# A change to a kernel

A Trainium2 kernel in Tile. Each change is traced through the code before it is run; then its result is given, and at the end why.

## The inputs

From the reference program:

~~~python
D_MODEL = 2048
BATCH = 1
SEQ = 256
DEPTH = 2
HEAD_DIM = 128
MIX_WIDTH = D_MODEL
GDN_HEADS = MIX_WIDTH // (2 * HEAD_DIM)
GDN_WIDTH = GDN_HEADS * HEAD_DIM
LRU_WIDTH = MIX_WIDTH - GDN_WIDTH
LRU_BLOCK = HEAD_DIM
LRU_BLOCKS = LRU_WIDTH // LRU_BLOCK
FOX_HEADS = MIX_WIDTH // (2 * HEAD_DIM)
FOX_WIDTH = FOX_HEADS * HEAD_DIM
MOBA_HEADS = (MIX_WIDTH - FOX_WIDTH) // HEAD_DIM
MOBA_WIDTH = MOBA_HEADS * HEAD_DIM
CONV_WIDTH = 4
GDN_CHUNK = 64
LRU_C = 8.0
FOX_Q_BLOCK = 128
MOBA_BLOCK = 256
MOBA_TOPK = 3
MOBA_Q_CHUNK = 16
ROPE_THETA = 500000.0
ROPE_DIM = HEAD_DIM // 4
D_FF = ((8 * D_MODEL + 3 * 256 - 1) // (3 * 256)) * 256
NORM_EPS = 1e-6
N_EVEN = (DEPTH + 1) // 2
N_ODD = DEPTH // 2
AB_SIZES = (GDN_WIDTH, GDN_WIDTH, GDN_WIDTH, GDN_WIDTH, GDN_HEADS, GDN_HEADS, LRU_WIDTH, LRU_WIDTH)
AB_IN = 4 * GDN_WIDTH + 2 * GDN_HEADS + 2 * LRU_WIDTH
CD_SIZES = (FOX_WIDTH, FOX_WIDTH, FOX_WIDTH, FOX_HEADS, MOBA_WIDTH, MOBA_WIDTH, MOBA_WIDTH)
~~~

The reference program's inputs, by name, type and shape:

~~~text
x: float32 [1, 256, 2048]
ab_norm: float32 [1, 2048]
ab_w_in: float32 [1, 2048, 6160]
ab_conv_qkv: float32 [1, 4, 3072]
ab_a_log: float32 [1, 8]
ab_dt_bias: float32 [1, 8]
ab_out_norm: float32 [1, 128]
ab_lru_conv_w: float32 [1, 4, 1024]
ab_lru_conv_b: float32 [1, 1024]
ab_lru_wa: float32 [1, 8, 128, 128]
ab_lru_ba: float32 [1, 1024]
ab_lru_wx: float32 [1, 8, 128, 128]
ab_lru_bx: float32 [1, 1024]
ab_lru_lambda: float32 [1, 1024]
ab_w_out: float32 [1, 2048, 2048]
cd_norm: float32 [1, 2048]
cd_w_in: float32 [1, 2048, 6152]
cd_f_bias: float32 [1, 8]
cd_w_out: float32 [1, 2048, 2048]
ffn_norm: float32 [2, 2048]
ffn_w_gate: float32 [2, 2048, 5632]
ffn_w_up: float32 [2, 2048, 5632]
ffn_w_down: float32 [2, 5632, 2048]
final_norm: float32 [2048]
~~~

## The kernel

This version passes the check below. Parts that the changes do not touch are left out, as marked.

~~~python
import concourse.bass as bass
from concourse import mybir
from concourse.mybir import dt
F32, F32R, I32 = dt.float32, dt.float32r, dt.int32
AF = mybir.ActivationFunctionType
ALU = mybir.AluOpType
AX = mybir.AxisListType
PSUM = bass.MemoryType.PSUM
D = 2048
T = 256
NK = D // 128
NH = 8
FF = 5632
NJ = FF // 128
NB = FF // 512
EPS = 1e-6
SCALE = 128 ** -0.5
_COLS = [("n0", 16), ("n1", 16), ("n2", 16), ("n3", 16), ("cq", 96), ("cl", 32), ("clb", 8),
         ("lba", 8), ("lbx", 8), ("lam", 8), ("on", 1), ("alog", 8), ("dtb", 8), ("fb", 8)]
COL, _o = {}, 0
for _n, _w in _COLS:
    COL[_n] = (_o, _o + _w)
    _o += _w
NCOL = _o
_TABS = [("ident", 128), ("e16", 16), ("e8", 8), ("ones", 128), ("vm", 128), ("u", 128), ("mz", 128), ("mpos", 128),
# ... lines 26 to 30 left out
NTAB = _o
NTAB0 = 280
class Phase:
    def tile(self, *a, **k):
        return self.pool.tile(*a, **k)
def body(tc, A, out):
    nc = tc.nc
    PE, S, V, G = nc.tensor, nc.scalar, nc.vector, nc.gpsimd
    from contextlib import ExitStack
    es = ExitStack()
    pool = lambda name, bufs, **kw: es.enter_context(tc.tile_pool(name=name, bufs=bufs, **kw))
    cst = pool("cst", 1)
    res = pool("res", 1)
    wr = pool("wr", 3)
    wh = pool("wh", 4)
    wl = pool("wl", 3)
    acc = pool("acc", 4, space=PSUM)
    msp = pool("msp", 4, space=PSUM)
    mx, ogp, fp = Phase(), Phase(), Phase()
    loads, more, big, few = [0], [], ["t2", 4], [5]
    spot = {}
    def phase(mixer):
        st = ExitStack()
        sub = lambda name, bufs: st.enter_context(tc.tile_pool(name=name, bufs=bufs))
        ogp.pool = sub("og" if mixer else "hid", 3 if mixer else 1)
        fp.pool = ogp.pool if mixer else sub("fp", 1)
        mx.pool = sub("mx" if mixer else "fx", 1)
        more[:] = [] if mixer else [1]
        loads[0] = -12
        return st
    def ms(shape, name):
        return msp.tile(shape, F32, tag="ms", name=name)
    h = res.tile([128, 2, D], F32, name="h", tag="h", bufs=1)
    kept = pool("kept", 1, space=bass.MemoryType.DRAM).tile([128, 2, D], F32, name="kept")
    X = res.tile([128, NK, 2, T], F32R, name="X", tag="X")
    tab = cst.tile([128, NTAB], F32, name="tab")
    col = cst.tile([128, NCOL], F32, name="col")
# ... lines 68 to 72 left out
    for _ in range(4):
# ... lines 74 to 76 left out
    def rsqrt(y, x, tmp):
        V.tensor_scalar(out=tmp.bitcast(I32), in0=x.bitcast(I32), scalar1=1, scalar2=None, op0=ALU.logical_shift_right)
        V.tensor_scalar(out=y.bitcast(I32), in0=tmp.bitcast(I32), scalar1=-1, scalar2=0x5F3759DF,
                        op0=ALU.mult, op1=ALU.add)
        for _ in range(3):
            V.tensor_tensor(out=tmp, in0=y, in1=y, op=ALU.mult)
            V.scalar_tensor_tensor(out=tmp, in0=tmp, scalar=-0.5, in1=x, op0=ALU.mult, op1=ALU.mult)
            V.scalar_tensor_tensor(out=y, in0=tmp, scalar=1.5, in1=y, op0=ALU.add, op1=ALU.mult)
    def log1p_exp_negabs(y, x, n, name, u=None):
        small = dict(tag="sm", bufs=12) if n <= 16 else dict(tag="sl", bufs=3)
        z = mx.tile([128, n], F32, name=name + "_z", **small)
        z2 = mx.tile([128, n], F32, name=name + "_z2", **small)
        if u is None:
            u = mx.tile([128, n], F32, name=name + "_u", **small)
# ... lines 91 to 103 left out
    def start(gen, pace=2):
        if next(gen, tasks) is not tasks:
            tasks.append([count[0], gen, pace])
    def step(t):
        tasks.remove(t)
        if next(t[1], tasks) is not tasks:
            tasks.append([count[0], *t[1:]])
    def run(gen):
        while True:
            try:
                next(gen)
            except StopIteration as e:
                return e.value
    def need(what):
        while what not in done:
            step(tasks[0])
    def finish():
        while tasks:
            step(tasks[0])
    def tick():
        count[0] += 1
        n = 0
        odd = not more and count[0] % 2
        for t in list(tasks)[::turns[0]]:
            if count[0] - t[0] >= t[2] and n < (2 if more else 4) and not (odd and t[2] > 1):
                step(t)
                n += 1
    def load(src):
        loads[0] += 1
        if more and loads[0] > 0 and loads[0] % 7 in (1, 3, 5, 6):
            raw = mx.tile([128, 1024], F32, name="raw4", tag="raw4", bufs=4)
        else:
            raw = wr.tile([128, 1024], F32, name="raw")
        nc.sync.dma_start(raw, src)
        return raw
    def paired(w):
        return w.rearrange("p (k s r) -> p k r s", k=2, s=2)
    def by_two(x):
        return x.rearrange("p (s r) -> p r s", s=2)
    def in_turn(P):
        return P.rearrange("p (r s) -> p s r", s=2)
    def halves(x):
        return x.rearrange("p (s r) -> p s r", s=2)
    def split(raw):
        hi = wh.tile([128, 1024], F32R, name="whi")
        lo = wl.tile([128, 1024], F32R, name="wlo")
        S.copy(hi, raw)
        V.tensor_sub(lo, raw, hi.bitcast(F32))
        return hi, lo
    def unit(src):
        return split(load(src))
    def wstat(src, wide=False, mid=None, spare=False):
        n = 2 if wide else 1
        P = ms([128, n, T], "Pw") if spare else acc.tile([128, n, T], F32, name="Pw", tag="acc")
# ... lines 158 to 172 left out
    def first(src, n, w):
        m = T + n * 128
        xw = [h.rearrange("p a b -> p (a b)")] + [ogp.tile([128, 4 * D // 2], F32, name=f"xw{i}", tag="og") for i in range(3)]
        xw = [t[:, 0:4 * m].rearrange("p (k n) -> p k n", n=m) for t in xw]
        Ps = [acc.tile([128, T], F32, name="Pw", tag="acc") for _ in range(n)]
# ... lines 178 to 182 left out
        for u in range(NK // 2):
            hi = wh.tile([128, 1024], F32R, name="whi")
            lo = wl.tile([128, 1024], F32R, name="wlo")
# ... lines 186 to 210 left out
    def squares(sq):
# ... lines 212 to 220 left out
        P = ms([128, 2], "Prs")
# ... lines 222 to 224 left out
        dg = nrm["dg"] = mx.tile([128, 2, 128], F32, name="dg", tag="t1", bufs=few[0])
        for t in range(2):
            V.tensor_scalar_mul(dg[:, t], tb["ident"], nrm["rs"][:, t:t + 1])
    def scaled(P, name, scale=1.0, tag="t1", bufs=5):
        a = mx.tile([128, T], F32, name=name, tag=tag, bufs=bufs)
        S.copy(halves(a), in_turn(P[:, 1]))
        V.tensor_tensor(out=halves(a), in0=in_turn(P[:, 0]), in1=halves(a), op=ALU.add)
        if scale == 1.0:
            V.tensor_tensor(out=a, in0=a, in1=nrm["rb"], op=ALU.mult)
        else:
            V.scalar_tensor_tensor(out=a, in0=a, scalar=scale, in1=nrm["rb"], op0=ALU.mult, op1=ALU.mult)
        return a
    def xstat(xk, srcs, tail=0):
        Ps = [acc.tile([128, 512], F32, name=f"Px{t}", tag="acc") for t in range(2)]
        n = len(srcs) * 2
        held = []
        for u, src in enumerate(srcs):
# ... lines 242 to 260 left out
    ssp = res.tile([128, 2, 4], F32, name="ssp")
    nrm = {}
    def sumsq(g, *ts):
        for t in ts or range(2):
            j = (mx.tile([128, 1024], F32, name="junk", tag="a", bufs=1)[:, 0:512] if more else
                 mx.tile([128, 512], F32, name="junk", tag=big[0], bufs=big[1]))
            S.activation(j, h[:, t, g * 512:(g + 1) * 512], AF.Square, accum_out=ssp[:, t, g:g + 1])
    def to_x(g, w, late=False):
        if late:
            yield
        for kt in range(4 * g, 4 * g + 4):
            if kt % 4 and not late:
                yield
            P = ms([128, T], "Pt")
            for t in range(2):
                PE.transpose(P[:, t * 128:(t + 1) * 128], h[:, t, kt * 128:(kt + 1) * 128], tb["ident"])
            S.activation(X[:, kt, 0], P, AF.Copy, scale=w[:, kt:kt + 1])
            V.scalar_tensor_tensor(out=X[:, kt, 1], in0=P, scalar=w[:, kt:kt + 1], in1=X[:, kt, 0].bitcast(F32),
                                   op0=ALU.mult, op1=ALU.subtract)
    def rstd(P=None):
        x = mx.tile([128, 2], F32, name="rx", tag="sm", bufs=12)
        tmp = mx.tile([128, 2], F32, name="rt", tag="sm", bufs=12)
        rs = res.tile([128, 2], F32, name="rs", tag="rs", bufs=2)
        if P is None:
            V.tensor_reduce(out=x, in_=ssp, axis=AX.X, op=ALU.add)
            P = x
        V.tensor_scalar(out=x, in0=P, scalar1=1.0 / D, scalar2=EPS, op0=ALU.mult, op1=ALU.add)
        rsqrt(rs, x, tmp)
        nrm["rs"] = rs
    def rstd_rows():
        dg = nrm["dg"]
        P = ms([128, 2, 128], "Prb")
        for t in range(2):
            PE.matmul(P[:, t], tb["ones"], dg[:, t], start=True, stop=True)
        rb = res.tile([128, T], F32, name="rb", tag="rb", bufs=1)
        S.copy(rb, P.rearrange("p a b -> p (a b)"))
        nrm["rb"] = rb
    def summed(Y, p, last, w):
        def f():
            for t in range(2):
                for c in range(2):
                    hs = h[:, t, (2 * p + c) * 512:(2 * p + c + 1) * 512]
                    V.tensor_tensor(out=hs, in0=Y.F[t, c], in1=hs, op=ALU.add)
            for c in range(2):
                sumsq(2 * p + c)
        def turned(g):
            def f():
                start(to_x(g, w), 1)
                if g == 3:
                    finish()
            return f
        at = [(last.plain[1 + 3 * c], 0) for c in range(2)] if p == 0 else [(Y.plain[-1], 0)] * 2
        return [(Y.plain[-1], 0, f)] + [(*z, turned(2 * p + c)) for c, z in enumerate(at)]
    def norm_then(w):
        def f(g):
            sumsq(g)
            start(to_x(g, w, late=True))
            if g == 3:
                finish()
        return f
    def combine(f, r=None):
        c = (spot["cc4"]() if "cc4" in spot else
             mx.tile([128, 4, 2, 128], F32, name="cc4", **(dict(tag="a", bufs=1) if more else dict(tag="ha", bufs=2))))
        if r is None:
            r = fp.tile([128, 2, 4, 2, 128], F32R, name="comb", tag="comb", bufs=4)
# ... lines 326 to 334 left out
    def combine_x(x4, r=None):
        f = (spot["cf"]() if "cf" in spot else
             mx.tile([128, 4, T], F32, name="cf", **(dict(tag="de", bufs=1) if more else dict(tag="hb", bufs=2))))
        V.tensor_tensor(out=f, in0=x4[:, :, 0].bitcast(F32), in1=x4[:, :, 1].bitcast(F32), op=ALU.add)
        return run(combine([f[:, :, t * 128:(t + 1) * 128] for t in range(2)], r))
    class Step:
        def __init__(self, tag, load, use, ready=None, after=None, unit=None):
            self.tag, self.load, self.use, self.ready, self.after, self.unit = tag, load, use, ready, after, unit
            self.needs, self.free, self.place, self.sum = [], self, None, None
    class Mix:
        def __init__(self, src, x, comb, nd, pool, tag, first=False, places=None):
            self.places = places
            self.pool, self.tag, self.comb, self.ns = pool, tag, comb, len(comb)
            self.n = 2 * (nd - self.ns)
            self.F, self.left = {}, {}
            self.src, self.x = src, x
            sevens = [(self.seven_apart if places else self.seven)(m) for m in comb]
            self.early = [y[i] for i in range(4) for y in sevens]
            self.direct = [y[i] for i in range(4, 7) for y in sevens]
            self.plain = [self.simple(i, u, first) for m in range(nd) if m not in comb for u in (2 * m, 2 * m + 1) for i in range(2)]
            self.after = []
        def bank(self, t, i):
            if (t, i) not in self.F:
                self.F[t, i] = self.pool.tile([128, 512], F32, name=f"F{t}{i}", tag=self.tag)
                self.left[t, i] = [0, self.ns, self.ns + self.n + self.ns * (t * i == 0)]
            return self.F[t, i]
        def add(self, t, i, A, w):
            P = self.bank(t, i)
            z = self.left[t, i]
            hi, lo = (paired(v) for v in w)
            z[0] += 1
            skip = 0 < z[1] < z[0]
            for kk in range(2):
                xh, xl = A(kk)
                PE.matmul(P, xh, hi[:, kk], start=z[0] == 1 and kk == 0, stop=False, skip_group_check=skip)
                PE.matmul(P, xh, lo[:, kk], start=False, stop=False, skip_group_check=skip)
                PE.matmul(P, xl, hi[:, kk], start=False, stop=kk == 1 and z[0] in z[1:], skip_group_check=skip)
        def xs(self, k, t):
            return [self.x(k)[:, j, t * 128:(t + 1) * 128] for j in range(2)]
        def simple(self, i, u, first):
            b = {}
            def use(w, tt=(0, 1)):
                for t in tt:
                    self.add(t, i, lambda kk: self.xs(2 * u + kk, t), w)
            return Step("first" if first else "raw",
                        lambda raw: nc.sync.dma_start(raw, self.src(i, u)), use, unit=(i, use))
        def seven(self, m):
# ... lines 382 to 385 left out
            def get(name, i, u):
                def f(raw):
                    b[name] = raw
                    nc.sync.dma_start(raw, src(i, u))
                return f
            def first_sum():
                V.tensor_tensor(out=b["b11"], in0=b["b11"], in1=b["b12"], op=ALU.add)
                G.dma_start(b["b12"], src(1, 2 * m + 1), accum_op=ALU.add)
                return b["b11"]
            def second_sum():
                V.tensor_tensor(out=b["b11"], in0=b["b11"], in1=b["b22"], op=ALU.add)
                return b["b11"]
            def third_sum():
                G.dma_start(b["b11"], src(0, 2 * m + 1), accum_op=ALU.add)
            y = [Step("ha", get("b11", 0, 2 * m), lambda w: self.add(0, 0, q(0, 0), w)),
                 Step("hb", get("b12", 1, 2 * m), lambda w: self.add(0, 1, cx(0), w), first_sum),
                 Step("hc", get("b22", 1, 2 * m + 1), lambda w: self.add(1, 1, cx(2), w), second_sum, third_sum),
                 Step(None, None, lambda w: self.add(1, 0, cx(1), w), lambda: b["b12"]),
                 Step(None, None, lambda w: self.add(0, 1, cx(3), w), lambda: b["b22"]),
                 Step("raw", get("b21", 0, 2 * m + 1), lambda w: self.add(0, 0, q(1, 0), w)),
                 Step(None, None, lambda w: self.add(1, 0, q(1, 1), w), lambda: b["b11"])]
# ... lines 407 to 409 left out
        def seven_apart(self, m):
            b = {}
            cx = lambda i: lambda kk: [self.comb[m]()[:, j, i, kk] for j in range(2)]
            q = lambda j, t: lambda kk: self.xs(4 * m + 2 * j + kk, t)
            src, place = self.src, lambda tag: self.places(tag, m)
            def get(name, i, u):
                def f(raw):
                    b[name] = raw
                    nc.sync.dma_start(raw, src(i, u))
                return f
            def both(raw):
                get("b11", 0, 2 * m)(raw)
                get("b12", 1, 2 * m)(place("hb"))
            def first_sum():
                b["s"] = place("ha")
                V.tensor_tensor(out=b["s"], in0=b["b11"], in1=b["b12"], op=ALU.add)
                G.dma_start(b["b12"], src(1, 2 * m + 1), accum_op=ALU.add)
            def second_sum():
                V.tensor_tensor(out=b["s"], in0=b["s"], in1=b["b22"], op=ALU.add)
                return b["s"]
            def third_sum():
                G.dma_start(b["s"], src(0, 2 * m + 1), accum_op=ALU.add)
            y = [Step("raw", both, lambda w: self.add(0, 0, q(0, 0), w)),
                 Step(None, None, lambda w: self.add(0, 1, cx(0), w), lambda: b["s"]),
                 Step("hc", get("b22", 1, 2 * m + 1), lambda w: self.add(1, 1, cx(2), w), second_sum, third_sum),
                 Step(None, None, lambda w: self.add(1, 0, cx(1), w), lambda: b["b12"]),
                 Step(None, None, lambda w: self.add(0, 1, cx(3), w), lambda: b["b22"]),
                 Step("raw", get("b21", 0, 2 * m + 1), lambda w: self.add(0, 0, q(1, 0), w)),
                 Step(None, None, lambda w: self.add(1, 0, q(1, 1), w), lambda: b["s"])]
            y[2].needs, y[6].needs = [y[1]], [y[2]]
            y[0].sum, y[2].place = first_sum, lambda: place("hc")
            return y
        def middle(self):
            o = {}
            F = self.F
            def copy():
                o["d"] = spot["de"]() if "de" in spot else mx.tile([128, 2, 512], F32, name="de", tag="de", bufs=1)
                S.copy(o["d"][:, 0], F[0, 0])
            def sums():
                d, e = (o["d"][:, j] for j in range(2))
                V.tensor_tensor(out=d, in0=F[1, 1], in1=d, op=ALU.add)
                V.tensor_tensor(out=e, in0=F[0, 1], in1=d, op=ALU.subtract)
            def back():
                S.copy(F[0, 1], o["d"][:, 1])
            def last():
                d, e = (o["d"][:, j] for j in range(2))
                V.tensor_tensor(out=F[1, 1], in0=e, in1=F[1, 0], op=ALU.subtract)
                V.tensor_tensor(out=F[1, 0], in0=F[1, 0], in1=d, op=ALU.add)
            n = self.ns
            return [(self.early[n - 1], 1, copy), (self.early[3 * n - 1], 1, sums), (self.early[3 * n - 1], 2, back),
                    (self.early[4 * n - 1], 1, last)]
    def by_halves(last):
        held = []
        def use(y, i, f):
            def g(w):
                held.append((i, f, w))
                if len(held) == len(last):
                    for t in range(2):
                        for i1, f1, w1 in sorted(held, key=lambda z: z[0]):
                            f1(w1, (t,))
            return g
        for y in last:
            y.use = use(y, *y.unit)
    def held_order(blocks, held=3):
        order = []
        for Y in blocks:
            by_halves(Y.plain[-held:])
            d, body = list(Y.direct), list(Y.plain)
            order += Y.early
            many = 2 if Y.ns < 3 else 5
            while d or body:
                order += d[:many] + body[:1]
                d, body = d[many:], body[1:]
        return order
    def stream(order, puts, guard=None, wide=2, small=0, tight=None, besides=()):
        at = [0, 0, 0]
        where = {id(y): k for k, y in enumerate(order)}
        g = None
        other = lambda tag, k: spot[tag](k) if tag in spot else fp.tile([128, 1024], F32R, name=tag, tag=tag, bufs=2)
        slots, turn = {}, [0]
        bufs = dict(wr=3, raw=wide, rawb=1, ha=2, hb=2, hc=2)
        sums = [k for k, y in enumerate(order) if y.sum]
        def loads_to(n, must=False):
            while at[2] < min(n, len(order)):
# ... lines 494 to 497 left out
                elif y.tag:
                    extra = y.tag == "raw" and turn[0] % 5 in ((1, 3) if wide == 2 else (1,))
                    if y.tag == "raw" and turn[0] % 5 == 3 and at[2] in besides:
                        extra, y.tag = True, "rawb"
                    tag = y.tag if extra or y.tag in bufs and y.tag != "raw" else "wr"
                    q = slots.setdefault(tag, [])
                    if len(q) == bufs[tag]:
                        k = where[id(q[0])]
                        if k >= at[1]:
                            if not must:
                                return
                            low(k)
                        q.pop(0)
                    q.append(y.free)
                    turn[0] += y.tag in ("raw", "rawb")
                    y.raw = (wr.tile([128, 1024], F32, name="raw") if tag == "wr" else
                             spot[tag](at[2]) if tag in spot else
                             mx.tile([128, 1024], F32, name=tag, tag=tag, bufs=bufs[tag]))
                    y.load(y.raw)
                at[2] += 1
        def ahead(n):
            while at[0] < min(n + 1, len(order)):
# ... lines 520 to 525 left out
                y.hi = (other("thi", k) if k % 6 in (1, 4) and k >= small else
                        wh.tile([128, 1024], F32R, name="whi"))
                S.copy(y.hi, y.raw)
                at[0] += 1
                if at[0] > 1:
                    low(at[0] - 2)
            while at[1] < min(n, len(order)):
                low(at[1])
        def low(k):
            while at[1] <= k:
                y, j = order[at[1]], at[1]
                y.lo = (other("tlo", j) if j % 5 in (1, 3) and j >= small else
                        wl.tile([128, 1024], F32R, name="wlo"))
                V.tensor_sub(y.lo, y.raw, y.hi.bitcast(F32))
                at[1] += 1
                if y.after:
                    y.after()
        for n, y in enumerate(order):
            for f in puts.get(n, []):
                f()
            if y is guard:
                g = tc.manual_schedule(engines={V.engine, S.engine, PE.engine})
                g.__enter__()
            loads_to(n + 8)
            while sums and sums[0] <= n + 5:
                k = sums.pop(0)
                loads_to(k + 1, True)
# ... lines 553 to 562 left out
    def ffn(L, then, fin=None):
        gu, dn = A[f"gu{L}"], A[f"dn{L}"]
        cx, ch, blocks = {}, {}, []
        def turned(Y, hid, j, want):
            o = {}
            def first():
                a = o["a"]
                o["P"] = []
                for t in range(2):
                    P = Y.pool.tile([128, 4, 128], F32, name="Ph", tag=Y.tag)
# ... lines 573 to 577 left out
                if want:
                    f = mx.tile([128, 2, 4, 128], F32, name="f", tag="de", bufs=1)
# ... lines 580 to 582 left out
            def second():
                for P, d in o["P"]:
                    V.tensor_tensor(out=d[:, :, 1], in0=P, in1=d[:, :, 0].bitcast(F32), op=ALU.subtract)
                if want:
                    o["c"] = combine(o["f"])
                    next(o["c"])
            def part():
                next(o["c"])
            def last():
                ch[j] = run(o["c"])
            return o, [(3, first), (4, second)] + ([(6, part), (8, part), (9, last)] if want else [])
        def values(Y, hid, j, want):
            rs = lambda t: nrm["rs"][:, t:t + 1]
            o, later = turned(Y, hid, j, want)
            def gate():
                o["a"] = mx.tile([128, 2, 512], F32, name="a", tag="a", bufs=1)
                for t in range(2):
                    S.activation(o["a"][:, t], Y.F[t, 0], AF.Silu, scale=rs(t))
            def product():
                for t in range(2):
                    v = o["a"][:, t]
                    V.scalar_tensor_tensor(out=v, in0=Y.F[t, 1], scalar=rs(t), in1=v, op0=ALU.mult, op1=ALU.mult)
            return [(Y.plain[-1], 0, gate), (Y.plain[-1], 1, product)] + [(Y.plain[-1], *z) for z in later]
        def residual(Y, p):
            def half(i):
                def f():
                    for t in range(2):
                        hs = h[:, t, (2 * p + i) * 512:(2 * p + i + 1) * 512]
                        V.tensor_tensor(out=hs, in0=Y.F[t, i], in1=hs, op=ALU.add)
                return f
            return [(Y.plain[-1], 0, half(0)), (Y.plain[-1], 1, half(1))]
        hid = ogp.tile([128, 16, 2, T], F32R, name="hid", tag="hid")
        b, events = 0, []
        for groups, down in (((0, 2, 2, 2), (2, 2)), ((2, 2, 2, 2), (2, 2)), ((2, 2, 2), (1, 1))):
            piece = len(groups)
            for j in range(piece + 2):
                space = (msp, "ms") if len(blocks) % 2 else (acc, "acc")
                if j < piece:
                    Y = Mix(lambda i, u, b=b: gu[b, u, i], lambda k: X[:, k], {m: lambda m=m: cx[m] for m in range(groups[j])}, 4,
# ... lines 622 to 624 left out
                else:
                    p = j - piece
                    Y = Mix(lambda i, u, u0=2 * (b - piece), p=p: dn[2 * p + i, u0 + u], lambda k: hid[:, k],
# ... lines 628 to 633 left out
        order, tail = [], []
        for Y in blocks:
# ... lines 636 to 656 left out
        Z, Y = blocks[-2:]
# ... lines 658 to 673 left out
            def add(t, i):
                hs = h[:, t, (2 + i) * 512:(3 + i) * 512]
                V.tensor_tensor(out=hs, in0=Y.F[t, i], in1=hs, op=ALU.add)
            fin(add)
    def small_proj(src, n):
        raw = mx.tile([128, NK, n], F32, name="sraw", tag="t1", bufs=few[0])
        nc.sync.dma_start(raw, src)
        yield
        w = mx.tile([128, NK, 2, n], F32R, name="sw2", tag="t2", bufs=4)
# ... lines 683 to 685 left out
        P = ms([2 * n, 2 * T], "Ps")
# ... lines 687 to 689 left out
        sp = mx.tile([2 * n, 2, T], F32, name="sp", tag=big[0], bufs=big[1])
        S.copy(sp.rearrange("p a (s r) -> p a s r", s=2), P.rearrange("p (a r s) -> p a s r", a=2, s=2))
        for _ in range(2 + (n == 8)):
            yield
        Q = ms([128, 2, n], "Psq")
# ... lines 695 to 698 left out
        o = mx.tile([128, 2, n], F32, name="so", tag="so", bufs=1)
# ... lines 700 to 702 left out
    def conv(P, w, bias=None):
        x = mx.tile([128, T], F32, name="cx", tag="cx", bufs=2)
# ... lines 705 to 710 left out
        c = mx.tile([128, T], F32, name="cv", tag="cv", bufs=4)
# ... lines 712 to 719 left out
    def mixer0():
        W = A["w0w"]
        beta = mx.tile([128, 2, NH], F32, name="beta")
        gg = mx.tile([128, 2, NH], F32, name="gg")
        eG = mx.tile([128, 2, 2, NH], F32, name="eG")
        neG = mx.tile([128, NH], F32, name="neG")
        eye = mx.tile([128, 128], F32R, name="eye")
        low = mx.tile([128, 1, 128], F32R, name="low")
        c8 = mx.tile([128, 8], F32, name="c8")
        decs = []
        def gates():
            xs = mx.tile([128, 24], F32, name="xs")
            e = mx.tile([128, 48], F32, name="e")
            y = mx.tile([128, 24], F32, name="y24")
# ... lines 734 to 756 left out
            dall = ogp.tile([128, NH * 256 + 32], F32, name="dec", tag="og")
# ... lines 758 to 760 left out
            ghi = mx.tile([128, 2, NH], F32R, name="ghi", tag="sm", bufs=12)
            glo = mx.tile([128, 2, NH], F32, name="glo", tag="sm", bufs=12)
            vmr = mx.tile([128, 128], F32R, name="vmr")
# ... lines 764 to 766 left out
            def rates(hds):
                if hds[0] >= NH:
                    return
                hi, lo = vgs[hds[0]] = [mx.tile([128, 2, 2, 128], F32R, name="vg", tag="t2", bufs=4) for _ in range(2)]
                for i, hd in enumerate(hds):
                    for ch in range(2):
                        S.activation(hi[:, ch, i], tb["u"], AF.Copy, scale=ghi[:, ch, hd:hd + 1].bitcast(F32))
                V.tensor_tensor(out=lo, in0=tb["u"].unsqueeze(1).unsqueeze(1).to_broadcast([128, 2, 2, 128]),
                                in1=glo[:, :, hds[0]:hds[0] + 2].unsqueeze(3).to_broadcast([128, 2, 2, 128]), op=ALU.mult)
            def sums(hds):
                P = ms([128, 2, 2, 128], "Pd")
                whole = P.rearrange("p a b c -> p (a b) c")
                PE.matmul(whole, eye, low[:, 0:1].to_broadcast([128, 4, 128]), start=True, stop=False)
                hi, lo = (g.rearrange("p a b c -> p (a b) c") for g in vgs.pop(hds[0]))
                PE.matmul(whole, vmr, hi, start=False, stop=False)
                PE.matmul(whole, vmr, lo, start=False, stop=True)
                d = dall[:, hds[0] * 256:hds[0] * 256 + 512].rearrange("p (i c n) -> p c i n", i=2, c=2)
                S.copy(d, P)
# ... lines 785 to 802 left out
        HS = mx.tile([128, 8, T], F32, name="HS", tag="hs", bufs=1)
        def lru_tile(n, P, lw):
            R, XI = lsc[0][:, 0], lsc[0][:, 1]
# ... lines 806 to 816 left out
        def lru_scan():
            while not all(f"lru{n}" in done for n in range(8)):
                yield
            R, XI = lsc[0][:, 0], lsc[0][:, 1]
# ... lines 821 to 827 left out
            for n in range(0, 10, 2):
                if n < 8:
                    a2 = mx.tile([128, 2, T], F32, name="a2", tag="t2", bufs=4)
# ... lines 831 to 848 left out
        hst = mx.tile([128, 2, NH, 2, 128], F32, name="hst", tag="hst", bufs=1)
        kts = mx.tile([128, NH, 128], F32, name="kts", tag="kts", bufs=1)
        def head_conv(hd, i, P, dst):
            c = conv(P, cl["cq"][:, 4 * (8 * i + hd):4 * (8 * i + hd) + 4])
            if dst is None:
                S.activation(c, c, AF.Silu)
                return c
            for ch in range(2):
                S.activation(dst[ch], c[:, ch * 128:(ch + 1) * 128], AF.Silu)
        def pair_task(pr):
# ... lines 859 to 862 left out
            x, tmp, r = (mx.tile([128, 2, 2, 2], F32, name=f"ss{i}", tag="sm", bufs=12) for i in range(3))
            for j, hd in enumerate(hds):
# ... lines 865 to 871 left out
                for which in range(2):
                    for ch in range(2):
                        sq = mx.tile([128, 128], F32, name="sq", tag="t2", bufs=4)
# ... lines 875 to 879 left out
            if h0 == 0:
                cols[gr] = mx.tile([128, 4, 2, 4], F32, name="cc", tag="cc", bufs=2)
# ... lines 882 to 887 left out
            for hh, hd in enumerate(hds, h0):
# ... lines 889 to 902 left out
                if hh == 0:
                    mats[gr] = ogp.tile([128, 4, 8, 128], F32, name="gsc", tag="og")
                    G.memset(mats[gr][:, 2:], 0.0)
                CA = mats[gr][:, 0:2]
# ... lines 907 to 916 left out
        def group_task(gr):
# ... lines 918 to 922 left out
            Xi = mx.tile([128, 8, 32], F32, name="Xi", tag="xi", bufs=1)
            Vc = mx.tile([128, 8, 32], F32, name="Vc", tag="t1", bufs=few[0])
            L = mx.tile([128, 8, 16], F32, name="L16", tag="l16", bufs=3)
            Xs = mx.tile([128, 8, 16], F32, name="X16", tag="l16", bufs=3)
            tmp = mx.tile([128, 8, 16], F32, name="tmp16", tag="l16", bufs=3)
            quarters = [slice(32 * i, 32 * i + 32) for i in range(4)]
            compact = lambda: mx.tile([128, 8, 32], F32, name="xt", tag="xt", bufs=1)
            def turned():
                xt = compact()
                V.transpose(out=xt, in_=Xi)
                return xt
# ... lines 934 to 951 left out
                V.tensor_scalar_mul(Xi[:, :, 16 * i:16 * i + 16], Xs, tb["half"][:, i:i + 1])
# ... lines 953 to 959 left out
            V1 = mx.tile([128, 8, 16], F32, name="V1", tag="t1", bufs=few[0])
# ... lines 961 to 972 left out
            V1 = mx.tile([128, 8, 32], F32, name="V3", tag="t1", bufs=few[0])
# ... lines 974 to 1006 left out
            for ch in range(2):
                z = [heads[hd][1][:, ch] for hd in hds]
                yield
                if ch == 1:
                    zt = mx.tile([128, 4, 128], F32, name="zv", tag="t2", bufs=4)
# ... lines 1012 to 1022 left out
                y = mx.tile([128, 4, 128], F32, name="y", tag="t2", bufs=4)
                S.copy(y, Py)
                yield
                if ch == 0:
                    PS = ms([128, 4, 128], "PS")
                    for hh, hd in enumerate(hds):
                        PE.matmul(PS[:, hh], heads[hd][2], y[:, hh], start=True, stop=True)
                    Sst = mx.tile([128, 4, 128], F32, name="Sst", tag="Sst", bufs=1)
# ... lines 1031 to 1034 left out
                o = mx.tile([128, 4, 128], F32, name="orw", tag="orw", bufs=2)
# ... lines 1036 to 1047 left out
            so = mx.tile([128, 2, 4], F32, name="sso", tag="sm", bufs=12)
            for ch, o in enumerate(outs):
                for hh in range(4):
                    j = mx.tile([128, 128], F32, name="junk2", tag="t2", bufs=4)
                    S.activation(j, o[:, hh], AF.Square, accum_out=so[:, ch, hh:hh + 1])
            yield
            r2 = mx.tile([128, 2, 4], F32, name="rq4b", tag="sm", bufs=12)
            r3 = mx.tile([128, 2, 4], F32, name="rq4c", tag="sm", bufs=12)
# ... lines 1056 to 1066 left out
            if gr == 0:
                mats["O"] = ogp.tile([128, 8, 2, T], F32R, name="Od", tag="og")
            yield
            for ch, o in enumerate(outs):
                PT = ms([128, 4, 128], "PT")
# ... lines 1072 to 1075 left out
                V.scalar_tensor_tensor(out=d[:, :, 1], in0=PT, scalar=cl["on"][:, 0:1], in1=d[:, :, 0].bitcast(F32),
                                       op0=ALU.mult, op1=ALU.subtract)
            done.add(f"group{gr}")
        def zproj(zg):
            Ps = xstat(lambda k: X[:, k], [A["w0x"][zg, u] for u in range(8)])
            zsil = mx.tile([128, 2, 512], F32, name="zsil", tag="zs", bufs=2)
            for t in range(2):
                S.activation(zsil[:, t], Ps[t], AF.Silu, scale=nrm["rs"][:, t:t + 1])
            zs[zg] = zsil
        waiting, qks, vals = [], {}, {}
        def convs(n):
            for hd, which, P in [waiting.pop(0) for _ in waiting[:n]]:
                if hd not in qks:
                    qks[hd] = [mx.tile([128, 2, 128], F32, name="qk0", tag="qk0", bufs=4), hst[:, 0, hd]]
                c = head_conv(hd, (1, 0, 2)[which], P, [q[:, which] for q in qks[hd]] if which < 2 else None)
                if which == 2:
                    vals[hd] = c
                elif which == hd % 2 == 1:
                    start(pair_task(hd // 2), 1)
        def ready():
            rstd_rows()
            start(gates(), 1)
            convs(2)
        order = [(2 * p + i, which) for p in range(4) for i, which in ((0, 0), (0, 1), (1, 0), (1, 1), (0, 2), (1, 2))]
# ... lines 1100 to 1121 left out
        lsc.append(ogp.tile([128, 2, 8, T], F32, name="lsc", tag="og"))
        for n in range(8):
            lw = mx.tile([128, 2, 128], F32, name="lw", tag="t1", bufs=few[0])
# ... lines 1125 to 1127 left out
        Ol = ogp.tile([128, 8, 2, T], F32R, name="Ol", tag="og")
        us = []
        def gated():
            for n in range(0, 8, 2):
                while f"hs{n + 1}" not in done or len(us) < n + 2:
                    yield
                for i in (n, n + 1):
                    tc.keep_in_program_order(S.activation(us[i], us[i], AF.Gelu_apprx_tanh))
                for i in (n, n + 1):
                    V.tensor_tensor(out=us[i], in0=us[i], in1=HS[:, i], op=ALU.mult)
                    S.copy(Ol[:, i, 0], us[i])
                    V.tensor_sub(Ol[:, i, 1], us[i], Ol[:, i, 0].bitcast(F32))
                yield
            done.add("gated")
        start(gated(), 1)
        wo, pre = A["wo0"], []
        for n in range(8):
            if n == 3:
                need("group1")
                soon = mx.tile([128, 4, 1024], F32, name="soon", tag="hst", bufs=1)
# ... lines 1148 to 1152 left out
        Od, cx, held = mats["O"], {}, {}
        def place():
            need("gated")
            parts = [ogp.tile([128, 4, 1024], F32, name="held", tag="og"),
                     mx.tile([128, 2, 1024], F32, name="hc", tag="hs", bufs=1)]
            held.update(ha=[parts[0][:, 0], parts[0][:, 1]], hb=[parts[0][:, 2], parts[0][:, 3]],
                        hc=[parts[1][:, 0], parts[1][:, 1]], turn=dict(ha=0, hb=0, hc=0))
            more_hi = mx.tile([128, 4, 1024], F32R, name="thl", tag="hst", bufs=1)
            held.update(thi=[more_hi[:, 0], more_hi[:, 1]], tlo=[more_hi[:, 2], more_hi[:, 3]])
            held["turn"].update(thi=0, tlo=0)
        def next_of(tag):
            def f(_):
                held["turn"][tag] += 1
                return held[tag][held["turn"][tag] % 2]
            return f
        def comb_of(m):
            f = mx.tile([128, 4, T], F32, name="cf", tag="kts", bufs=1)
            c = mx.tile([128, 4, 2, 128], F32, name="cc4", tag="zs", bufs=2)
            spot.update(cf=lambda: f, cc4=lambda: c)
            r = X[:, 8 + 4 * m:12 + 4 * m].rearrange("p a b c -> p (a b c)").rearrange("p (j i k n) -> p j i k n", j=2, i=4, k=2)
            cx[m] = combine_x(Od[:, 4 * m:4 * m + 4], r)
        spot.update({tag: next_of(tag) for tag in ("ha", "hb", "hc", "thi", "tlo")})
        spot["raw"] = lambda _: mx.tile([128, 1024], F32, name="raw", tag="zs", bufs=2)
        spot["de"] = lambda: mx.tile([128, 2, 512], F32, name="de", tag="kts", bufs=1)
        xk = lambda k: Od[:, k] if k < 8 else Ol[:, k - 8]
        blocks = [Mix(lambda c, u, p=p: wo[2 * p + c, u], xk, {m: lambda m=m: cx[m] for m in range(2 * p)}, 4,
                      acc, "acc", first=p == 0) for p in range(2)]
        order = held_order(blocks)
        for y, raw in zip(order, pre):
            y.tag, y.raw = None, raw
        where = {id(y): k for k, y in enumerate(order)}
        puts = {2: [lambda: comb_of(0)], 5: [lambda: comb_of(1)], 7: [place]}
        for p, Y in enumerate(blocks):
            for y, w, f in (Y.middle() if p else []) + summed(Y, p, blocks[1], cl["n1"]):
                puts.setdefault(where[id(y)] + 1 + w, []).append(f)
        stream(order, puts, wide=1, small=10, tight=blocks[0].plain[-1])
        spot.clear()
    def mixer1():
        nonlocal h
        lf = mx.tile([128, 2, NH], F32, name="lf")
        lw = mx.tile([128, 2, 40], F32, name="lfw")
        nf = mx.tile([40, 3, 128], F32R, name="nf", tag="Sst", bufs=1)
        def forget():
            ff = yield from small_proj(A["w1s"], 8)
            xf = mx.tile([128, 2, NH], F32, name="xf", tag="nl", bufs=1)
# ... lines 1198 to 1217 left out
        rope = mx.tile([128, 2, 2, 1, 32], F32, name="rope")
        nc.sync.dma_start(rope, A["rope"])
        vv = []
        cmb = ogp.tile([128, 2, 2, 4, 2, 128], F32R, name="cmb", tag="og", bufs=2)
        Of = ogp.tile([128, 8, 2, T], F32R, name="Of", tag="og", bufs=2)
        rq = mx.tile([128, 2], F32, name="rq")
        cx, wo = [{}, {}], A["wo1"]
        Om = []
        def comb_of(m):
            if m < 2:
                cx[0][m] = combine_x(X[:, 4 * m:4 * m + 4], cmb[:, m])
                return
            third = ogp.tile([128, 2, 4, 2, 128], F32R, name="third", tag="half", bufs=2)
            cx[0][m] = combine_x(X[:, 4 * m:4 * m + 4], third)
        room, temps, held = [], [], {}
        def leave():
            for t in range(2):
                G.dma_start(kept[:, t], h[:, t])
            room.append(res.tile([128, 4, 1024], F32, name="room", tag="h", bufs=1))
        def restore(c):
            def f():
                nonlocal h
                if c == 0:
                    h = res.tile([128, 2, D], F32, name="h", tag="h", bufs=1)
                cs = slice(512 * c, 512 * c + 512)
                G.dma_start(h[:, :, cs], kept[:, :, cs])
            return f
        def place(tag, m):
            if m == 2:
                return room[0][:, ("ha", "hb", "hc").index(tag)]
            if (tag, m) not in held:
                held[tag, m] = mx.tile([128, 1024], F32, name=tag, tag=tag, bufs=2)
            return held[tag, m]
        def in_place(f, c):
            spot.update(cf=lambda: f.rearrange("p (k n) -> p k n", k=4),
                        cc4=lambda: c.rearrange("p (i k n) -> p i k n", i=4, k=2))
        def comb_of_heads(m):
            if not temps:
                temps.append(ogp.tile([128, 2, 2, 1024], F32, name="temps", tag="og", bufs=2))
            in_place(*(temps[0][:, m, i] for i in range(2)))
            r = X[:, 4 * m:4 * m + 4].rearrange("p a b c -> p (a b c)").rearrange("p (j i k n) -> p j i k n", j=2, i=4, k=2)
            cx[1][m] = combine_x(Of[:, 4 * m:4 * m + 4], r)
            spot.pop("cf"), spot.pop("cc4")
        def rates():
            rstd()
            V.tensor_scalar_mul(rq, nrm["rs"], -SCALE)
        def attend(i, hd, q, k, O):
            if i == 0:
                sel = mx.tile([40, 128], F32R, name="sel", tag="kt", bufs=2)
# ... lines 1267 to 1271 left out
            for dst, qs, ks in ((sc[:, 0], q[:, 0], k[:, 0]), (wide, q[:, 1], k.rearrange("p a b -> p (a b)"))):
                PE.matmul(dst, qs, ks, start=i == 1, stop=i == 1 or dst is wide)
            p = mx.tile([128, 3, 128], F32, name="pr", tag="t2", bufs=4)
            m = mx.tile([128, 2], F32, name="mxx", tag="sm", bufs=12)
            s = mx.tile([128, 2], F32, name="sxx", tag="sm", bufs=12)
            blocks = (p[:, 0], p[:, 1:3].rearrange("p a b -> p (a b)"))
            for b, (x, mask) in enumerate(((sc[:, 0], tb["mpos"]), (wide, tab[:, TAB["mz"][0]:TAB["mpos"][1]]))):
                V.tensor_tensor_reduce(out=blocks[b], in0=x, in1=mask, scale=1.0, scalar=3e38, op0=ALU.add, op1=ALU.min,
                                       accum_out=m[:, b:b + 1])
            for b in range(2):
                S.activation(blocks[b], blocks[b], AF.Exp, scale=-1.0, bias=m[:, b:b + 1], accum_out=s[:, b:b + 1])
            V.reciprocal(s, s)
            for b in range(2):
                S.activation(blocks[b], blocks[b], AF.Copy, scale=s[:, b:b + 1])
            yield
            PT = ms([128, 3, 128], "PpT")
            for b in range(3):
                PE.transpose(PT[:, b], p[:, b], tb["ident"])
            pt = mx.tile([128, 3, 128], F32, name="pt", tag="t2", bufs=4)
# ... lines 1291 to 1299 left out
        def spaced(gen, lag, gap):
            for _ in range(lag):
                yield
            for _ in gen:
                for _ in range(gap):
                    yield
        def values(Y, i):
            pairs = (((0, 0), (0, 1)), ((1, 1), (1, 0))) if Y.ns else (((0, 0), (1, 0)), ((0, 1), (1, 1)))
            def f(j):
                def g():
                    if j == 0:
                        vv.append(ogp.tile([128, 2, 1024], F32, name="vv", tag="half", bufs=2))
                    for t, c in pairs[j]:
                        S.activation(vv[i][:, t, c * 512:(c + 1) * 512], Y.F[t, c], AF.Copy, scale=nrm["rs"][:, t:t + 1])
                return g
            return [(Y.plain[-1], 2 * j, f(j)) for j in range(2)]
        def heads(Y, i, half):
            a, qk = {}, []
            def scaled_rows(t):
                def f():
                    for w in (1, 0) if t else (0, 1):
                        x = a[t, w] = mx.tile([128, 4, 128], F32, name="aq", tag="a", bufs=3)
                        S.activation(x.rearrange("p a b -> p (a b)"), Y.F[t, w], AF.Copy, scale=(nrm["rs"] if w else rq)[:, t:t + 1])
                        if i == 1:
                            r, tabs = x[:, :, 0:32], [rope[:, t, j].to_broadcast([128, 4, 32]) for j in range(2)]
                            sw = mx.tile([128, 4, 32], F32, name="sw", tag="t1", bufs=few[0])
                            for c in (0, 16):
                                V.tensor_tensor(out=sw[:, :, c:c + 16], in0=r[:, :, 16 - c:32 - c], in1=tabs[1][:, :, c:c + 16], op=ALU.mult)
                            V.tensor_tensor(out=r, in0=r, in1=tabs[0], op=ALU.mult)
                            V.tensor_tensor(out=r, in0=r, in1=sw, op=ALU.add)
                return f
            def turn(t):
                def f():
                    for w in range(2):
                        if t == 0:
                            qk.append(mx.tile([128, 4, 2, 128], F32, name="qk", tag="qk", bufs=2))
                        P = ms([128, 4, 128], "Pq")
                        for j in range(4):
                            PE.transpose(P[:, j], a[t, w][:, j], tb["ident"])
                        S.copy(qk[w][:, :, t], P)
                return f
            def begin():
                if i == half == 0:
                    need("forget")
                if i == 1:
                    Om.append(ogp.tile([128, 4, 2, T], F32R, name="Om", tag="half", bufs=2) if half == 0 else X[:, 12:16])
                for j in range(4):
                    O = Om[half][:, j] if i else Of[:, 4 * half + j]
                    lag, gap = (2 * j, 2) if i == half == 1 else (3 * j, 4)
                    start(spaced(attend(i, 4 * half + j, qk[0][:, j], qk[1][:, j], O), lag, gap), 1)
            return [(Y.plain[-1], w, f) for w, f in ((0, scaled_rows(0)), (2 + i, turn(0)), (2 + i, scaled_rows(1)), (4 + i, turn(1)), (5 + i, begin))]
        few[0] = 2
        big[:] = ["a", 3]
        events, blocks = [], []
        residual = lambda Y, p: summed(Y, p, blocks[7], cl["n3"])
        parts = ((values, 0), (heads, 0, 0), (heads, 0, 1), (values, 1), (heads, 1, 0), (heads, 1, 1), (residual, 0), (residual, 1))
        for b, (after, *args) in enumerate(parts):
            j = int(after is residual)
            src, x = ((lambda c, u, b=b: A["w1x"][2 * b + c, u], lambda k: X[:, k]),
                      (lambda c, u, p=args[0]: wo[2 * p + c, u], lambda k: Of[:, k] if k < 8 else Om[k // 4 - 2][:, k % 4]))[j]
            Y = Mix(src, x, {m: lambda m=m, j=j: cx[j][m] for m in range(3 if b in (1, 2, 3) else 2 if b else 0)}, 4, acc, "acc",
                    first=b == 0, places=place)
            blocks.append(Y)
        order = held_order(blocks, 2)
        for (after, *args), Y in zip(parts, blocks):
            events += (Y.middle() if Y.ns else []) + after(Y, *args)
        where = {id(y): k for k, y in enumerate(order)}
        puts = {}
        for y, w, f in [(order[3], 0, rates), (order[4], 0, lambda: start(forget(), 1)), (order[5], 0, lambda: comb_of(0)),
                        (order[7], 0, lambda: comb_of(1)), (order[1], 0, leave), (order[8], 0, lambda: comb_of(2)),
                        *((blocks[6].early[1 + c], 0, restore(c)) for c in range(4)),
                        (blocks[5].direct[-1], 0, lambda: comb_of_heads(0)),
                        (blocks[5].plain[3], 0, lambda: comb_of_heads(1))] + events:
            puts.setdefault(where[id(y)] + 1 + w, []).append(f)
        for u in range(4, 8):
            puts.setdefault(where[id(blocks[6].plain[2 * u - 8])], []).append(lambda u=u: (need(f"head1{2 * u - 8}"), need(f"head1{2 * u - 7}")))
        spot["rawb"] = lambda _: room[0][:, 3]
        stream(order, puts, wide=1, besides=range(where[id(blocks[1].early[0])], where[id(blocks[6].early[0])]))
        spot.clear()
        big[:] = ["t2", 4]
    with phase(True):
# ... lines 1381 to 1387 left out
    def first_half(g, twice=False):
        if g is None:
            fo.append(res.tile([128, 3, D], F32, name="fin", tag="X"))
# ... lines 1391 to 1405 left out
        def mean(t, i):
            V.scalar_tensor_tensor(out=(z, x)[i][t], in0=ssp[:, t, 2 + i:3 + i], scalar=1.0 / D,
                                   in1=z[t] if i else part[:, t:t + 1], op0=ALU.mult, op1=ALU.add)
        def root(t):
            S.activation(y[t], ssp[:, t, 3:4], AF.Sqrt, scale=1.0 / D, bias=z[t])
        def rate(t):
            V.reciprocal(z[t], y[t])
            V.scalar_tensor_tensor(out=y[t], in0=x[t], scalar=z[t], in1=y[t], op0=ALU.mult, op1=ALU.add)
            V.reciprocal(y[t], y[t])
        def ready(t, g, eng=nc.sync):
            if g < 2:
                S.activation(o[:, t, cs[g]], o[:, t, cs[g]], AF.Copy, scale=y[t])
            else:
                V.scalar_tensor_tensor(out=o[:, t, cs[g]], in0=h[:, t, cs[g]], scalar=y[t], in1=o[:, 2, cs[g]],
                                       op0=ALU.mult, op1=ALU.mult)
            eng.dma_start(out[:, t, cs[g]], o[:, t, cs[g]])
# ... lines 1422 to 1432 left out
    part, pre, xf, yf, zf = (res.tile([128, 2], F32, name=f"fin{i}") for i in range(5))
# ... lines 1434 to 1436 left out
def layout(inputs):
    import numpy as np
    I = {k: np.asarray(v) for k, v in inputs.items()}
    f = np.float32
    ca = np.ascontiguousarray
    def wtiles(w, cols):
        return ca(np.stack([w[:, c:c + 128].reshape(-1, 128, 128).reshape(2, 8, 128, 128).transpose(0, 2, 1, 3).reshape(2, 128, -1)
                            for c in cols]))
    def xgroups(w, cols):
        return ca(np.stack([w[:, c:c + 512].reshape(-1, 2, 128, 256, 2).transpose(0, 2, 1, 4, 3).reshape(-1, 128, 1024)
                            for c in cols]))
# ... lines 1448 to 1482 left out
    half = 16
# ... lines 1484 to 1494 left out
def kernel(**inputs):
# ... lines 1496 to 1501 left out
    A = {n: nc.dram_tensor(f"in_{n}", a.shape, dt.from_np(a.dtype), kind="ExternalInput").ap() for n, a in arrays.items()}
    out = nc.dram_tensor("out_h", (128, 2, D), F32, kind="ExternalOutput").ap()
# ... lines 1504 to 1508 left out
~~~

## The check

Each version is built for the chip and then run in the instruction-level simulator with its race detector on. The run must end, and the outputs must be finite and agree with the reference within bounds. A version can fail by a data race, a semaphore race, a deadlock, NaN or inf, wrong values, a read of memory that it has not written, or a refusal by the build. The simulator fills memory that was never written with NaN and refuses most reads of bytes that still belong to an earlier tile. Tile gives a tile its slot at its first write; tiles of one tag take their slots in the order in which the code first writes them, while other ready work may be reordered; a deadlock over slots is found when the kernel is built. The race detector takes semaphore waits and drains, with what follows from them, as order. Queue order serves between TensorE's matmuls and transposes, except in the row-tile case below; on another engine it does not order a compute instruction's write after an earlier compute instruction's read, whatever the distance. It also counts as data races, when nothing orders them, two engines on one PSUM bank and 32-partition quadrant, reads included; two matmuls from different row tiles of one tiling mode into one bank and quadrant; and two Pool instructions in which different Q7 cores both read or both write the same 16 partitions, the cores being counted from each operand's start partition. A wait on an engine's compute instruction covers its earlier compute instructions. Most reads of SBUF or PSUM bytes last written under another tensor's name are refused, padding included.

## Change 1, to the kernel above

~~~diff
--- before.py
+++ after.py
@@ -470,12 +470,18 @@
             return g
         for y in last:
             y.use = use(y, *y.unit)
-    def held_order(blocks, held=3):
-        order = []
+    def held_order(blocks, held=3, mixed=0):
+        order, tail = [], []
         for Y in blocks:
             by_halves(Y.plain[-held:])
             d, body = list(Y.direct), list(Y.plain)
-            order += Y.early
+            e = list(Y.early)
+            r = -(-len(e) // max(len(tail), 1))
+            while e or tail:
+                order += e[:r] + tail[:1]
+                e, tail = e[r:], tail[1:]
+            if Y is blocks[0] and mixed:
+                body, tail = body[:-mixed], body[-mixed:]
             many = 2 if Y.ns < 3 else 5
             while d or body:
                 order += d[:many] + body[:1]
@@ -1224,11 +1230,10 @@
         cx, wo = [{}, {}], A["wo1"]
         Om = []
         def comb_of(m):
-            if m < 2:
-                cx[0][m] = combine_x(X[:, 4 * m:4 * m + 4], cmb[:, m])
-                return
-            third = ogp.tile([128, 2, 4, 2, 128], F32R, name="third", tag="half", bufs=2)
-            cx[0][m] = combine_x(X[:, 4 * m:4 * m + 4], third)
+            r = cmb[:, m] if m < 2 else ogp.tile([128, 2, 4, 2, 128], F32R, name="third", tag="half", bufs=2)
+            in_place(*(mx.tile([128, 1024], F32, name="hc", tag="hc", bufs=2) for _ in range(2)))
+            cx[0][m] = combine_x(X[:, 4 * m:4 * m + 4], r)
+            spot.pop("cf"), spot.pop("cc4")
         room, temps, held = [], [], {}
         def leave():
             for t in range(2):
@@ -1357,10 +1362,10 @@
             j = int(after is residual)
             src, x = ((lambda c, u, b=b: A["w1x"][2 * b + c, u], lambda k: X[:, k]),
                       (lambda c, u, p=args[0]: wo[2 * p + c, u], lambda k: Of[:, k] if k < 8 else Om[k // 4 - 2][:, k % 4]))[j]
-            Y = Mix(src, x, {m: lambda m=m, j=j: cx[j][m] for m in range(3 if b in (1, 2, 3) else 2 if b else 0)}, 4, acc, "acc",
+            Y = Mix(src, x, {m: lambda m=m, j=j: cx[j][m] for m in range(3 if b in (1, 2, 3) else 2 if b else 0)}, 4, *((msp, "ms") if b == 1 else (acc, "acc")),
                     first=b == 0, places=place)
             blocks.append(Y)
-        order = held_order(blocks, 2)
+        order = held_order(blocks, 2, 4)
         for (after, *args), Y in zip(parts, blocks):
             events += (Y.middle() if Y.ns else []) + after(Y, *args)
         where = {id(y): k for k, y in enumerate(order)}
~~~

### Trace

1. The hunks, in order.
- `held_order` gains `mixed=0`, a list `tail`, and a loop that interleaves `Y.early` with `tail`. With `mixed`, block 0's last plain steps move there.
- `comb_of` in `mixer1`: `cf` and `cc4` become two [128, 1024] F32 tiles of tag `hc`, bufs 2. They were `hb` and `ha`.
- The `Mix` of `b == 1` takes pool `msp`, tag `ms`. All other blocks keep `acc`.
- The call becomes `held_order(blocks, 2, 4)`.

2. Other callers. `mixer0` calls `held_order(blocks)`. Block 0 has ns=0, so `e` and `tail` are empty and the loop does nothing. Block 1 has ns=2, so e=8 and r=ceil(8/1)=8. One trip adds all eight and `tail[:1]` is empty, so that order is unchanged.

3. The new order in `mixer1`. Block 0 has 4·2·2=16 plain steps, so body = 12 and tail = 4. Block 1 has ns=3, early=12, r=3. The result is 0..11 body; 12,13,14 y[0] for m=0,1,2; 15 tail; 16-18 y[1]; 19 tail; 20-22 y[2]; 23 tail; 24-26 y[3]; 27 tail; direct from 28. Then `e` and `tail` are both empty, and block 2 gets r=len(e). Every step appears exactly once, so the counts in `left` still match their matmuls.

4. Does the held pair of block 0 break anything? `by_halves(Y.plain[-2:])` covers steps 23 and 27. Step 23 only stores `(hi, lo)`, and its matmuls come at 27. Its hi (23%6=5) is `whi`; 24, 26 and 27 are also `whi`, and 25 is `thi`. Four live `whi` tiles fit 4 bufs, and 24 releases at its own matmul. Its lo (23%5=3) is `tlo`; 26 is the other `tlo`, and 24, 25 and 27 are `wlo` (3 bufs). Step 28's `tlo` waits only for matmul 26 or 27, and neither needs step 28. No cycle.

5. Do two blocks now share banks? Block 0 holds four `acc` tiles until `values` at 28 and 30. Block 1 opens F00 at 12, F01 at 16, F11 at 20 and F10 at 24. These are `ms` tiles of 512 fp32, one bank each, and `msp` has 4 bufs. Had both used `acc`, block 0's release would have needed a later step, but the pools are distinct. Block 2 on `acc` follows block 0's evacuation. Its first writes wait for the copies of `values`, which depend on block 0 alone.

6. Who else takes `ms` while block 1 holds four? `forget` starts at 5 (order[4]+1) and takes `P` and `Q` through `small_proj`. With pace 1 it steps at about every tick, if `stream` ticks once per step; that line is left out. P falls near 7 and Q near 15 or earlier, while block 1 holds at most one slot (F00 from 12). The rest of `forget` is left out and may take more. If one came after 24, its first write would wait until F00 or F01 is released by `scaled_rows(0)`. That function needs block 1's matmuls, `nrm["rs"]`/`rq` from step 4, and two of three `a` slots. It needs nothing of `forget`, even if `sp` still holds the third `a`. Other ready work may be reordered past the waiting write, so no cycle shows.

7. The exit of block 1 through `ms`. Events at +1: `scaled_rows(0)` reads F00 and F01. At +3, `turn(0)` takes two `ms` tiles, then `scaled_rows(1)` reads F10 and F11. The fourth `a` tile (bufs 3) waits for `turn(0)`'s transposes. Those need two `ms` slots, supplied by F00 and F01, already read. `turn(1)` follows, then `begin` with `need("forget")`. The `attend` tasks use `ms` while block 2 is on `acc`. The chain runs one way.

8. The middle arithmetic at its new places. `copy` is after early[2] (14), +2 = 16: F00 has its three adds, and the next add to it is a direct step. `sums` is after early[8] (22), +2 = 24: F01 finished at 18 and F11 at 22. `back` is at 25, before the first direct F01 add at 28. `last` is after early[11] (26), at 28, before any later add to F10 or F11. Puts run before the step's matmuls. The PSUM page of the Trainium skill says that VectorE and ScalarE writes leave `has_written` alone, so later matmuls accumulate onto these values; each bank's first matmul had `start` and the bits stay set. Tail matmuls between go to other banks.

9. Does `comb_of` collide with the weight buffers? The combs run at 6, 8 and 9. `loads_to(n + 8)` loads index 12 at n=5 at the earliest, where `both` calls `place("hb")` and keeps it in `held`. `first_sum` takes `ha` from n=7 (sum 12 ≤ n+5). With m=0 and 1 persistent, both `hb` and both `ha` slots are held from there on, so the old temporaries would have stood behind them. The new ones are on `hc`. The first `place("hc")` belongs to index 20, loaded at n=13 at the earliest. The six comb tiles precede the persistent ones in code order, two at a time on 2 slots, and each pair ends inside `run(combine(...))`. That closes it.

10. Shapes and names: 1024 = 4·256 for `cf` and 4·2·128 for `cc4`, both F32 in SBUF as before. `cf` is written by the `tensor_tensor` of `combine_x`; `cc4`'s write is in `combine`, left out, which meets the same shape and dtype as `comb_of_heads` gives it. `in_place` is defined later in `mixer1` but called only inside `stream`. The pops remove exactly what it set, and `rawb` stays in `spot`. `third` still precedes `vv` on tag `half`.

11. Are `room` and the forced loads in time? `leave` runs at 2; m=2's `hb` slice is loaded at index 14, n≥7. The rawb slice needs index ≥12, n≥5. At n=7 `loads_to(13, True)` may force `low(9)`, which is n+2. Before the change it was `loads_to(17, True)` at n=11 that might force `low(13)`, also n+2, since "first" steps all go to `wr`. Whether the hi exists there depends on `ahead` and the end of `stream`, partly left out, but the distance is unchanged. Tail steps 15, 19, 23 and 27 use `wr` and do not advance `turn`, so the raw/rawb rotation is unchanged.

12. Is combined data ready? `cmb` for m=0,1 and `third` are written by 9; the first use is y[1] at 16, and y[0] reads X directly. `rates` at 4 precedes `values` at 28. `vv[0]` is written at 28 and 30, before block 1's `begin` starts any `attend`.

13. Weighing. No certain fault appears. The riskiest new access is block 1's four `ms` banks beside `forget`'s tiles. It closes on `scaled_rows(0)` releasing F00 and F01 without needing `forget`, leaving some doubt over its unseen lines. The forecast is a pass.

Verdict before the run: it passes the check (chance of passing: 77 in 100).

### Result

The version passed the check.

## Why change 1 passed

A near version deadlocked:

~~~text
DeadlockException: Deadlock detected!
Tile fin_18862 (needed by I-18863, InstDMACopy from kernel.py::1397) is waiting for a slot of tag 'X' of pool 'res' (bufs=1); all of that tag's slots are held by X_80.
Tile sel_11252 (needed by I-11253, InstTensorCopy from kernel.py::1273) is waiting for a slot of tag 'kt' of pool 'mx' (bufs=2); all of that tag's slots are held by sel_11144, sel_11192.
Tile cf_10515 (needed by I-10516, InstTensorTensor from kernel.py::338) is waiting for a slot of tag 'hb' of pool 'mx' (bufs=2); all of that tag's slots are held by hb_10490, hb_10494.
[cut]
~~~

From that version to this one:

~~~diff
--- before.py
+++ after.py
@@ -1231,9 +1231,8 @@
         Om = []
         def comb_of(m):
-            if m < 2:
-                cx[0][m] = combine_x(X[:, 4 * m:4 * m + 4], cmb[:, m])
-                return
-            third = ogp.tile([128, 2, 4, 2, 128], F32R, name="third", tag="half", bufs=2)
-            cx[0][m] = combine_x(X[:, 4 * m:4 * m + 4], third)
+            r = cmb[:, m] if m < 2 else ogp.tile([128, 2, 4, 2, 128], F32R, name="third", tag="half", bufs=2)
+            in_place(*(mx.tile([128, 1024], F32, name="hc", tag="hc", bufs=2) for _ in range(2)))
+            cx[0][m] = combine_x(X[:, 4 * m:4 * m + 4], r)
+            spot.pop("cf"), spot.pop("cc4")
         room, temps, held = [], [], {}
         def leave():
~~~

The easiest place to break was the scratch of `comb_of`. The new order puts block 1's first early steps at 12, 13 and 14 instead of after 16 plain steps. Their loads call `both`, whose `place("hb")` keeps one `hb` tile each for m=0 and m=1. y[3] uses them at 24 and 25, and `held` hands the same tiles to every later block, so they keep their slots beyond that. The `loads_to(n + 8)` reach and the forced load for sums within `n + 5` bring these loads among the combs at 6, 8 and 9.

The near version still took `cf` from tag `hb`. Its message says `cf_10515` waits for `hb`, "held by hb_10490, hb_10494", which are likely those two. Most likely the waiting comb is the second. Its result feeds y[1] of m=1 at 17, ahead of the matmuls at 24 and 25 and of the later blocks' uses, all of which must end before the slots come free. The printed lines do not pin which comb it was.

Here `in_place(*(mx.tile([128, 1024], F32, name="hc", tag="hc", bufs=2) for _ in range(2)))` uses `hc`. Its first lasting user is index 20, loaded at n=13 at the earliest, after the last comb at 9. The rule, from the stated Tile behaviour, is that tiles of one tag get slots in code order of first write.

Block 1's banks hold too. It opens at 12, while block 0 is read at 28 and 30, so `(msp, "ms")` keeps the two apart.

On a chip. No chip run of this version is shown, and a pass in the simulator leaves that open.

The trace in hindsight. The forecast was right. Step 9 decided it: it names the lasting `hb` and `ha` tiles, says the old temporaries would have stood behind them, and shows six `hc` tiles ahead of index 20. Step 13 ranked the `ms` banks as the riskiest access; the near run shows the scratch tags were at least as sensitive. Step 6 rests on left-out lines of `forget` and `stream`, with its "near 7" and "near 15" guessed, and step 11 leaves the existence of the needed hi to left-out lines. The pass settles both doubts as far as slot deadlock in this build goes. Step 10 took the `cc4` write in `combine` on trust, and the pass supports it.

To carry over. When a reordering moves loads of long-held tiles earlier, list every short-lived tile of the same tag and check that each is first written before the lasting ones fill the slots, or uses a tag whose lasting users come later, or can wait because the last uses of the lasting ones need nothing of it or of the work behind it.
